# A change to a kernel

A Trainium2 kernel in Tile for eight cores. Each change is traced through the code before it is run; then its result is given, and at the end why.

## The inputs

From the reference program:

~~~python
D_MODEL = 1024
BATCH = 1
SEQ = 1024
DEPTH = 1
CHUNK = 64
N_MIXERS = 3
N_LAYERS_A = len(range(0, DEPTH, N_MIXERS))
N_LAYERS_B = len(range(1, DEPTH, N_MIXERS))
N_LAYERS_C = len(range(2, DEPTH, N_MIXERS))
RMS_EPS = 1e-6
D_FF = 4 * D_MODEL
CONV_W = 4
GDN_DK = 128
GDN_DV = 128
GDN_HEADS = D_MODEL // GDN_DK
GDN_QK = GDN_HEADS * GDN_DK
GDN_V = GDN_HEADS * GDN_DV
GDN_CONV_CH = 2 * GDN_QK + GDN_V
GDN_IN = GDN_CONV_CH + GDN_V + 2 * GDN_HEADS
S5_GROUP = 16
S5_GROUPS = D_MODEL // S5_GROUP
S5_STATE = 64
M2_INNER = 2 * D_MODEL
M2_HEAD_DIM = 64
M2_HEADS = M2_INNER // M2_HEAD_DIM
M2_GROUPS = 8
M2_HPG = M2_HEADS // M2_GROUPS
M2_STATE = 128
M2_BC = M2_GROUPS * M2_STATE
M2_CONV_CH = M2_INNER + 2 * M2_BC
M2_IN = M2_INNER + M2_CONV_CH + M2_HEADS
kernel_name = "hybrid_gdn_s5_ssd_trunk"
~~~

The reference program's inputs, by name, type and shape, before any split over the cores:

~~~text
x: bfloat16 [1, 1024, 1024]
norm_mix_g: bfloat16 [1, 1024]
norm_mlp_g: bfloat16 [1, 1024]
mlp_w1: bfloat16 [1, 1024, 4096]
mlp_w2: bfloat16 [1, 4096, 1024]
gdn_w_in: bfloat16 [1, 1024, 4112]
gdn_conv_w: bfloat16 [1, 4, 3072]
gdn_a_log: bfloat16 [1, 8]
gdn_dt_bias: bfloat16 [1, 8]
gdn_o_norm_g: bfloat16 [1, 128]
gdn_w_out: bfloat16 [1, 1024, 1024]
s5_w_in: bfloat16 [0, 1024, 1024]
s5_lam_re: bfloat16 [0, 64, 64]
s5_lam_im: bfloat16 [0, 64, 64]
s5_log_dt: bfloat16 [0, 64]
s5_b_re: bfloat16 [0, 64, 64, 16]
s5_b_im: bfloat16 [0, 64, 64, 16]
s5_c_re: bfloat16 [0, 64, 16, 64]
s5_c_im: bfloat16 [0, 64, 16, 64]
s5_d: bfloat16 [0, 1024]
s5_w_out: bfloat16 [0, 1024, 2048]
m2_w_in: bfloat16 [0, 1024, 6176]
m2_conv_w: bfloat16 [0, 4, 4096]
m2_conv_b: bfloat16 [0, 4096]
m2_dt_bias: bfloat16 [0, 32]
m2_a_log: bfloat16 [0, 32]
m2_d: bfloat16 [0, 32]
m2_norm_g: bfloat16 [0, 2048]
m2_w_out: bfloat16 [0, 2048, 1024]
final_norm_g: bfloat16 [1024]
~~~

## The kernel

This version passes the check below.

~~~python
import numpy as np
import ml_dtypes
import concourse.bass as bass
from concourse import mybir
from contextlib import ExitStack
BF = mybir.dt.bfloat16
F32 = mybir.dt.float32
AF = mybir.ActivationFunctionType
ALU = mybir.AluOpType
GROUPS = [list(range(8))]
SET_EXP = "natural_log_exp_and_others"
SET_SILU = "silu_and_others"
def input_shard_spec():
    return {}
def _consts():
    i = np.arange(128)
    bf = ml_dtypes.bfloat16
    ident = np.eye(128)
    r_, c_ = i[:, None], i[None, :]
    masks = []
    for lv in range(7):
        b = 1 << lv
        same2 = (r_ // (2 * b)) == (c_ // (2 * b))
        low = ((r_ // b) % 2 == 1) & ((c_ // b) % 2 == 0)
        m = -(same2 & low).astype(np.float64) - ident
        masks.append(m.T if lv == 0 else m)
    strict = np.where(c_ > r_, 0.0, -1e30)
    incl = np.where(c_ >= r_, 0.0, -1e30)
    cb = np.concatenate([ident] + masks + [strict, incl], axis=1).astype(bf)
    up = (r_ <= c_).astype(np.float32)
    cf = np.concatenate([up, np.ones((128, 128)), ident], axis=1).astype(np.float32)
    return cb, cf
def kernel(tc, ins, outs):
    nc = tc.nc
    out = outs[0]
    cb_np, cf_np = _consts()
    cb_d = nc.inline_tensor(cb_np, name="cb_tab")
    cf_d = nc.inline_tensor(cf_np, name="cf_tab")
    x2 = ins["x"][0]
    w_in = ins["gdn_w_in"][0].rearrange("(k p) c -> p k c", p=128)
    pid = nc.sync.partition_id()
    NOSYNC = mybir.DependencyInfo(mybir.DependencyClass.NoSync, mybir.DependencyReason.DATA)
    act_state = {"load": None, "users": []}
    def ins_of(h):
        return getattr(h, "ins", h)
    def use_set(name):
        ld = ins_of(nc.scalar.preload_act_table_set(name))
        for u in act_state["users"]:
            tc.add_manual_dep(ld, u.name, NOSYNC, reason="table order")
        act_state["load"], act_state["users"] = ld, []
    def act(out_, in_, func, **kw):
        i = ins_of(nc.scalar.activation(out_, in_, func, **kw))
        tc.add_manual_dep(i, act_state["load"].name, NOSYNC, reason="table order")
        act_state["users"].append(i)
    with ExitStack() as es:
        es.enter_context(nc.allow_non_contiguous_dma("small column loads"))
        es.enter_context(nc.allow_low_precision("bf16 operands"))
        P = lambda name, bufs=1: es.enter_context(tc.tile_pool(name=name, bufs=bufs))
        cpool = P("const")
        wpool = P("weights")
        pm_ = P("persist")
        tmp = P("tmp", 2)
        early_cm = tc.tile_pool(name="early", bufs=1, side="right")
        early = early_cm.__enter__()
        mid_cm = tc.tile_pool(name="mid", bufs=1)
        mid = mid_cm.__enter__()
        psp = es.enter_context(tc.tile_pool(name="ps", bufs=8, space=bass.MemoryType.PSUM))
        def ps(dt=F32):
            return psp.tile([128, 512 if dt == F32 else 1024], dt, name="ps", tag="ps")
        use_set(SET_EXP)
        cb = cpool.tile([128, 10 * 128], BF, name="cb")
        cf = cpool.tile([128, 384], F32, name="cf")
        nc.scalar.dma_start(cb[:, 0:128], cb_d[:, 0:128])
        xs = {}
        def load_x(c):
            xs[c] = early.tile([128, 1024], BF, name=f"xt{c}")
            nc.sync.dma_start(xs[c][:], x2[c * 128:(c + 1) * 128, :])
        wg = [early.tile([128, 8, 128 if s < 3 else 137], BF, name=f"wg{s}") for s in range(4)]
        def load_w(s):
            nc.sync.dma_start(wg[s][:, :, 0:128], w_in[:, :, bass.ds(pid * 128 + 1024 * s, 128)])
        rows = cpool.tile([28, 128], BF, name="rows")
        nc.gpsimd.dma_start(rows[12:20, :], ins["norm_mix_g"][0].rearrange("(k p) -> k p", p=128))
        nc.gpsimd.dma_start(rows[20:28, :], ins["norm_mlp_g"][0].rearrange("(k p) -> k p", p=128))
        load_x(0)
        load_x(1)
        load_x(2)
        load_x(3)
        for s in range(3):
            nc.sync.dma_start(rows[s * 4:(s + 1) * 4, :], ins["gdn_conv_w"][0][:, bass.ds(pid * 128 + 1024 * s, 128)])
        load_w(0)
        load_w(1)
        load_w(2)
        for c in range(4, 8):
            load_x(c)
        load_w(3)
        nc.sync.dma_start(wg[3][:, :, 128:137], w_in[:, :, bass.ds(pid + 4096, 9)])
        sc2 = cpool.tile([128, 2], BF, name="sc2")
        nc.sync.dma_start(sc2[:, 0:1], ins["gdn_a_log"][0:1, bass.ds(pid, 1)].to_broadcast([128, 1]))
        nc.sync.dma_start(sc2[:, 1:2], ins["gdn_dt_bias"][0:1, bass.ds(pid, 1)].to_broadcast([128, 1]))
        nc.sync.dma_start(cb[:, 128:1280], cb_d[:, 128:1280])
        nc.sync.dma_start(cf[:], cf_d[:, :])
        gor = cpool.tile([128, 128], BF, name="gor")
        nc.sync.dma_start(gor[:], ins["gdn_o_norm_g"][0:1, :].to_broadcast([128, 128]))
        xown = cpool.tile([128, 1024], BF, name="xown")
        nc.sync.dma_start(xown[:], x2[bass.ds(pid * 128, 128), :])
        wo = wpool.tile([128, 8, 1024], BF, name="wo")
        nc.sync.dma_start(wo[:], ins["gdn_w_out"][0].rearrange("(k p) c -> p k c", p=128))
        w1 = [wpool.tile([128, 8, 1024], BF, name=f"w1_{q}") for q in range(4)]
        w1v = ins["mlp_w1"][0].rearrange("(k p) c -> p k c", p=128)
        for q in range(4):
            nc.sync.dma_start(w1[q][:], w1v[:, :, q * 1024:(q + 1) * 1024])
        gfin = cpool.tile([128, 1024], BF, name="gfin")
        nc.sync.dma_start(gfin[:], ins["final_norm_g"].rearrange("(o d) -> o d", o=1).to_broadcast([128, 1024]))
        ident = cb[:, 0:128]
        lvm = [cb[:, 128 * (1 + l):128 * (2 + l)] for l in range(7)]
        negm = cb[:, 1024:1280]
        up = cf[:, 0:128]
        ones = cf[:, 128:256]
        identf = cf[:, 256:384]
        eps6 = cpool.tile([128, 1], F32, name="eps6")
        nc.vector.memset(eps6[:], 1e-6)
        eps128 = cpool.tile([128, 1], F32, name="eps128")
        nc.vector.memset(eps128[:], 128e-6)
        hot = cpool.tile([128, 128], BF, name="hot")
        nc.vector.memset(hot[:], 0.0)
        def warm(n):
            wp = ps()
            for i in range(n):
                nc.tensor.matmul(wp[:, 0:128], hot[:], hot[:], start=True, stop=True)
        warm(34)
        ssx = cpool.tile([128, 8], F32, name="ssx")
        rx = cpool.tile([128, 8], F32, name="rx")
        xT = early.tile([128, 8, 1024], BF, name="xT")
        rrow = early.tile([128, 1024], BF, name="rrow")
        pj = early.tile([128, 3, 1027], BF, name="pj")
        for s in range(3):
            nc.vector.memset(pj[:, s, 0:3], 0.0)
        cols = cpool.tile([128, 28], F32, name="cols")
        gmix = cpool.tile([128, 8], BF, name="gmix")
        gml = cols[:, 20:28]
        dg = cpool.tile([128, 12, 128], BF, name="dg")
        def columns():
            cp_ = ps()
            nc.tensor.matmul(cp_[:, 0:28], rows[:, :], cb[0:28, 0:28], start=True, stop=True)
            nc.vector.tensor_copy(cols[:], cp_[:, 0:28])
            nc.vector.tensor_copy(gmix[:], cols[:, 12:20])
            for j in range(12):
                nc.gpsimd.tensor_scalar(dg[:, j, :], ident, cols[:, j:j + 1], None, ALU.mult)
        def scale_w(s):
            nc.vector.tensor_tensor(wg[s][:], wg[s][:], gmix[:].unsqueeze(2).to_broadcast([128, 8, wg[s].shape[2]]), ALU.mult)
        def xpose(c):
            tp = ps(BF)
            for k in range(8):
                nc.tensor.transpose(tp[:, k * 128:(k + 1) * 128], xs[c][:, k * 128:(k + 1) * 128], ident)
            nc.vector.tensor_copy(xT[:, :, c * 128:(c + 1) * 128], tp[:].rearrange("p (k t) -> p k t", k=8))
            junk = tmp.tile([128, 1024], BF, name="junk")
            nc.scalar.activation(junk[:], xs[c][:], AF.Square, accum_out=ssx[:, c:c + 1])
        def xstat(hf):
            h = slice(hf * 4, hf * 4 + 4)
            lnx = tmp.tile([128, 4], F32, name="lnx")
            act(lnx[:], ssx[:, h], AF.Ln, bias=eps6[:], scale=1.0 / 1024)
            act(rx[:, h], lnx[:], AF.Exp, scale=-0.5)
            rb = tmp.tile([128, 4], BF, name="rb")
            nc.vector.tensor_copy(rb[:], rx[:, h])
            rp = ps()
            for cc in range(4):
                nc.tensor.matmul(rp[:, cc * 128:(cc + 1) * 128], rb[:, cc:cc + 1].to_broadcast([128, 128]), ident,
                                 start=True, stop=True)
            nc.vector.tensor_copy(rrow[:, hf * 512:(hf + 1) * 512], rp[:])
        sg = pm_.tile([128, 8, 128], BF, name="sg")
        zz = cpool.tile([128, 8, 2], F32, name="zz")
        qkv = pm_.tile([128, 8, 384], BF, name="qkv")
        dtb0 = cpool.tile([128, 2], F32, name="dtb0")
        ea = cpool.tile([128, 1], F32, name="ea")
        pps = {}
        def proj(hf, s):
            ts = slice(hf * 512, hf * 512 + 512)
            if hf == 0:
                scale_w(s)
            pp = ps()
            for k in range(8):
                nc.tensor.matmul(pp[:], wg[s][:, k, :], xT[:, k, ts], start=(k == 0), stop=(k == 7))
            pps[(hf, s)] = pp
        def projx(hf, s):
            ts = slice(hf * 512, hf * 512 + 512)
            nc.vector.tensor_tensor(pj[:, s, 3 + hf * 512:3 + hf * 512 + 512], pps[(hf, s)][:], rrow[:, ts], ALU.mult)
        def conv(c):
            cp = ps()
            for s in range(3):
                for t in range(4):
                    nc.tensor.matmul(cp[:, s * 128:(s + 1) * 128], pj[:, s, c * 128 + t:c * 128 + t + 128],
                                     dg[:, s * 4 + t, :], start=(t == 0), stop=(t == 3))
            act(qkv[:, c, :], cp[:, 0:384], AF.Silu)
        GP = {}
        def gate(c):
            gp = ps()
            for k in range(8):
                nc.tensor.matmul(gp[:, 0:137], xT[:, k, c * 128:(c + 1) * 128], wg[3][:, k, :],
                                 start=(k == 0), stop=(k == 7))
            GP[c] = gp
            nc.vector.scalar_tensor_tensor(zz[:, c, :], gp[:, 128:137:8], rx[:, c:c + 1], dtb0[:], ALU.mult, ALU.add)
        def gate_silu(c):
            act(sg[:, c, :], GP[c][:, 0:128], AF.Silu, scale=rx[:, c:c + 1])
        f2 = lambda t: t.rearrange("p c t -> p (c t)")
        nke = mid.tile([128, 8, 128], BF, name="nke")
        qe = mid.tile([128, 8, 128], BF, name="qe")
        ss = cpool.tile([128, 8, 2], F32, name="ss")
        eEX = [cpool.tile([128, 16], F32, name=f"eEX{h}") for h in range(2)]
        trT = [mid.tile([128, 2, 2, 128], BF, name=f"trT{g}") for g in range(4)]
        dT = [mid.tile([128, 2, 2, 128], BF, name=f"dT{g}") for g in range(4)]
        aq = [mid.tile([128, 2, 3, 128], BF, name=f"aq{g}") for g in range(4)]
        def trk(gi):
            tp = ps(BF)
            for cc in range(2):
                for s in range(2):
                    nc.tensor.transpose(tp[:, (cc * 2 + s) * 128:(cc * 2 + s + 1) * 128],
                                        qkv[:, gi * 2 + cc, s * 128:(s + 1) * 128], ident)
            nc.vector.tensor_copy(trT[gi][:].rearrange("p c s t -> p (c s t)"), tp[:, 0:512])
        def norms(c):
            for s in range(2):
                j2 = tmp.tile([128, 128], BF, name="j2")
                qk = qkv[:, c, s * 128:(s + 1) * 128]
                nc.vector.scalar_tensor_tensor(j2[:], qk, 1.0, qk, ALU.mult, ALU.mult, accum_out=ss[:, c, s:s + 1])
        D = [dict() for _ in range(2)]
        T4 = lambda n, w=4: tmp.tile([128, w], F32, name=n)
        T8 = lambda n, w=8: cpool.tile([128, w], F32, name=n)
        lnb, GG, g = T8("lnb"), T8("GG", 16), T8("g")
        def decay_sums():
            az = cpool.tile([128, 8, 2], F32, name="az")
            nc.vector.scalar_tensor_tensor(az[:], zz[:], -1.0, zz[:], ALU.mult, ALU.max)
            act(az[:], az[:], AF.Exp, scale=-1.0)
            l1 = cpool.tile([128, 8, 2], F32, name="l1")
            act(l1[:], az[:], AF.Ln, bias=1.0)
            spa = T8("spa")
            nc.vector.scalar_tensor_tensor(spa[:], zz[:, :, 0], 0.0, l1[:, :, 0], ALU.max, ALU.add)
            nc.vector.tensor_scalar(g[:], spa[:], ea[:], -1.0, ALU.mult, ALU.mult)
            nc.vector.scalar_tensor_tensor(lnb[:], zz[:, :, 1], 0.0, l1[:, :, 1], ALU.min, ALU.subtract)
        def cumsum():
            gps = ps()
            nc.tensor.matmul(gps[:, 0:8], up, g[:], start=True, stop=True)
            nc.tensor.matmul(gps[:, 8:16], ones, g[:], start=True, stop=True)
            nc.vector.tensor_copy(GG[:], gps[:, 0:16])
        def scalars(hf):
            hs = slice(hf * 4, hf * 4 + 4)
            h8 = slice(8 + hf * 4, 12 + hf * 4)
            lss = tmp.tile([128, 4, 2], F32, name="lss")
            act(lss[:, :, 0], ss[:, hs, 0], AF.Ln, bias=eps128[:], scale=128.0)
            act(lss[:, :, 1], ss[:, hs, 1], AF.Ln, bias=eps6[:])
            EX = T4("EX", 16)
            nc.vector.scalar_tensor_tensor(EX[:, 0:8].rearrange("p (c s) -> p c s", s=2), lss[:], -0.5,
                                           GG[:, hs].unsqueeze(2).to_broadcast([128, 4, 2]), ALU.mult, ALU.add)
            t1, nb = T4("t1"), T4("nb")
            nc.vector.scalar_tensor_tensor(t1[:], lss[:, :, 1], -0.5, lnb[:, hs], ALU.mult, ALU.add)
            nc.vector.tensor_tensor(nb[:], t1[:], GG[:, hs], ALU.subtract)
            nc.vector.tensor_tensor(EX[:, 8:12], nb[:], GG[:, h8], ALU.add)
            nc.vector.tensor_copy(EX[:, 12:16], GG[:, h8])
            D[hf].update(EX=EX, nb=nb)
        def decay(gi):
            hf, c2 = gi // 2, gi % 2
            EX, nb = D[hf]["EX"], D[hf]["nb"]
            ap_ = ps()
            for cc in range(2):
                for s in range(2):
                    nc.tensor.matmul(ap_[:, cc * 256 + s * 128:cc * 256 + (s + 1) * 128], trT[gi][:, cc, 1, :],
                                     trT[gi][:, cc, 1 - s, :], start=True, stop=True)
            for cc in range(2):
                gr = ps()
                lc = c2 * 2 + cc
                nc.tensor.matmul(gr[:, 0:256], ident, negm, start=True, stop=False)
                for s in range(2):
                    nc.tensor.matmul(gr[:, s * 128:(s + 1) * 128],
                                     EX[:, lc * 2 + 1 - s:lc * 2 + 2 - s].to_broadcast([128, 128]), identf,
                                     start=False, stop=(s == 1))
                act(dT[gi][:, cc, :, :].rearrange("p s t -> p (s t)"), gr[:, 0:256], AF.Exp, bias=nb[:, lc:lc + 1])
                nc.vector.tensor_tensor(aq[gi][:, cc, 0:2, :], ap_[:, cc * 256:cc * 256 + 256].rearrange("p (s t) -> p s t", s=2),
                                        dT[gi][:, cc, :, :], ALU.mult)
                nc.vector.tensor_tensor(aq[gi][:, cc, 0, :], aq[gi][:, cc, 0, :], ident, ALU.subtract)
        def tokscale(hf):
            e = eEX[hf]
            hs = slice(hf * 4, hf * 4 + 4)
            act(e[:], D[hf]["EX"][:], AF.Exp)
            for lc in range(4):
                c = hf * 4 + lc
                q_, k_ = qkv[:, c, 0:128], qkv[:, c, 128:256]
                nc.gpsimd.tensor_scalar(nke[:, c, :], k_, e[:, lc * 2 + 1:lc * 2 + 2], -1.0, ALU.mult, ALU.mult)
                nc.gpsimd.tensor_scalar(aq[c // 2][:, c % 2, 2, :], k_, e[:, 8 + lc:9 + lc], None, ALU.mult)
                nc.gpsimd.tensor_scalar(qe[:, c, :], q_, e[:, lc * 2:lc * 2 + 1], None, ALU.mult)
            nc.gpsimd.tensor_tensor(sg[:, hs, :], sg[:, hs, :], gor[:].unsqueeze(1).to_broadcast([128, 4, 128]), ALU.mult)
        TX, Y1 = {}, {}
        def A_of(c, j):
            return aq[c // 2][:, c % 2, j, :]
        def newTX(u):
            n = len(u)
            return mid.tile([128, n, 2, 128], BF, name=f"TX{n}", tag=f"TX{n}", bufs=4 if n == 2 else 8)
        bcu = lambda m, n: m.unsqueeze(1).to_broadcast([128, n, 128])
        def inv_start(u):
            n = len(u)
            t = newTX(u)
            av = aq[u[0] // 2][:, u[0] % 2:u[0] % 2 + n, 0, :]
            nc.vector.tensor_tensor(t[:, :, 1, :], av, bcu(lvm[0], n), ALU.mult)
            tp = ps(BF)
            for i in range(n):
                nc.tensor.transpose(tp[:, i * 128:(i + 1) * 128], t[:, i, 1, :], ident)
            nc.scalar.copy(t[:, :, 0, :], tp[:, 0:128 * n].rearrange("p (c t) -> p c t", c=n))
            TX[u] = t
        def inv_y(u, l):
            n = len(u)
            yp = ps()
            for i, c in enumerate(u):
                nc.tensor.matmul(yp[:, i * 128:(i + 1) * 128], A_of(c, 0), TX[u][:, i, 0, :], start=True, stop=True)
            y1 = tmp.tile([128, n, 128], BF, name=f"y{n}", tag=f"y{n}", bufs=4)
            nc.vector.tensor_tensor(y1[:], yp[:, 0:128 * n].rearrange("p (c t) -> p c t", c=n), bcu(lvm[l], n), ALU.mult)
            Y1[u] = y1
        def inv_z(u, l):
            n = len(u)
            t, y1 = TX[u], Y1[u]
            zp = ps()
            nt = newTX(u)
            for i in range(n):
                if l < 6:
                    nc.tensor.matmul(zp[:, i * 256:i * 256 + 128], t[:, i, 1, :], y1[:, i, :], start=True, stop=True)
                nc.tensor.matmul(zp[:, i * 256 + 128:i * 256 + 256], y1[:, i, :], t[:, i, 1, :], start=True, stop=True)
            if l < 6:
                nc.scalar.copy(nt[:].rearrange("p c s t -> p (c s t)"), zp[:, 0:256 * n])
            else:
                nc.scalar.copy(nt[:, :, 1, :], zp[:, 0:256 * n].rearrange("p (c s t) -> p c s t", c=n, s=2)[:, :, 1, :])
            TX[u] = nt
        uw = [mid.tile([128, 256], BF, name=f"uw{c}") for c in range(8)]
        mr = [mid.tile([128, 256], BF, name=f"mr{c}") for c in range(8)]
        def solve_u(u):
            for i, c in enumerate(u):
                t = TX[u][:, i, 1, :]
                up_ = ps()
                nc.tensor.matmul(up_[:, 0:128], t, qkv[:, c, 256:384], start=True, stop=True)
                nc.tensor.matmul(up_[:, 128:256], t, nke[:, c, :], start=True, stop=True)
                nc.scalar.copy(uw[c][:], up_[:, 0:256])
        def solve_m(u):
            for i, c in enumerate(u):
                mp = ps()
                nc.tensor.matmul(mp[:, 0:256], uw[c][:, 128:256],
                                 aq[c // 2][:, c % 2, 1:3, :].rearrange("p s t -> p (s t)"), start=True, stop=False)
                nc.tensor.matmul(mp[:, 0:128], qe[:, c, :], ident, start=False, stop=True)
                nc.vector.tensor_copy(mr[c][:], mp[:, 0:256])
        send = mid.tile([128, 8, 128], BF, name="send")
        so = cpool.tile([128, 8], F32, name="so")
        ro = cpool.tile([128, 8], F32, name="ro")
        S, OP, OG = {}, {}, {}
        def scan_s(c):
            sp_ = ps()
            nc.tensor.matmul(sp_[:, 0:128], A_of(c, 2), uw[c][:, 0:128], start=True, stop=(c == 0))
            if c:
                nc.tensor.matmul(sp_[:, 0:128], mr[c][:, 128:256], S[c - 1][:], start=False, stop=True)
            S[c] = tmp.tile([128, 128], BF, name="S", tag="S", bufs=3)
            if c:
                nc.vector.scalar_tensor_tensor(S[c][:], S[c - 1][:], eEX[c // 4][:, 12 + c % 4:13 + c % 4], sp_[:, 0:128],
                                               ALU.mult, ALU.add)
            else:
                nc.vector.tensor_copy(S[c][:], sp_[:, 0:128])
        def scan_o(c):
            op = OP[c] = ps()
            nc.tensor.matmul(op[:, 0:128], A_of(c, 1), uw[c][:, 0:128], start=True, stop=(c == 0))
            if c:
                nc.tensor.matmul(op[:, 0:128], mr[c][:, 0:128], S[c - 1][:], start=False, stop=True)
            jk = tmp.tile([128, 128], BF, name="jk")
            nc.scalar.activation(jk[:], op[:, 0:128], AF.Square, accum_out=so[:, c:c + 1])
            lo = tmp.tile([128, 1], F32, name="lo")
            act(lo[:], so[:, c:c + 1], AF.Ln, bias=eps6[:], scale=1.0 / 128)
            act(ro[:, c:c + 1], lo[:], AF.Exp, scale=-0.5)
        def scan_g(c):
            og = OG[c] = tmp.tile([128, 128], BF, name="og", tag="og", bufs=3)
            nc.vector.scalar_tensor_tensor(og[:], OP[c][:, 0:128], ro[:, c:c + 1], sg[:, c, :], ALU.mult, ALU.mult)
        def scan_t(c):
            tp = ps(BF)
            nc.tensor.transpose(tp[:, 0:128], OG[c][:], ident)
            nc.scalar.copy(send[:, c, :], tp[:, 0:128])
        for c in range(4):
            xpose(c)
        columns()
        xstat(0)
        for s in range(3):
            proj(0, s)
            projx(0, s)
        for c in range(4, 8):
            xpose(c)
        xstat(1)
        act(ea[:], sc2[:, 0:1], AF.Exp)
        nc.vector.memset(dtb0[:, 1:2], 0.0)
        nc.vector.tensor_copy(dtb0[:, 0:1], sc2[:, 1:2])
        scale_w(3)
        for c in range(8):
            gate(c)
        decay_sums()
        use_set(SET_SILU)
        for c in range(8):
            gate_silu(c)
        for c in range(4):
            conv(c)
            norms(c)
        cumsum()
        use_set(SET_EXP)
        proj(1, 0)
        projx(1, 0)
        trk(0)
        trk(1)
        proj(1, 1)
        scalars(0)
        projx(1, 1)
        proj(1, 2)
        projx(1, 2)
        decay(0)
        decay(1)
        tokscale(0)
        use_set(SET_SILU)
        U0, U1 = (0, 1), (2, 3)
        conv(4)
        norms(4)
        inv_start(U0)
        inv_start(U1)
        conv(5)
        norms(5)
        inv_y(U0, 1)
        inv_y(U1, 1)
        conv(6)
        norms(6)
        inv_z(U0, 1)
        inv_z(U1, 1)
        conv(7)
        norms(7)
        inv_y(U0, 2)
        inv_y(U1, 2)
        use_set(SET_EXP)
        trk(2)
        trk(3)
        inv_z(U0, 2)
        inv_z(U1, 2)
        scalars(1)
        for l in range(3, 7):
            inv_y(U0, l)
            inv_y(U1, l)
            if l == 3:
                decay(2)
            if l == 4:
                decay(3)
                tokscale(1)
            inv_z(U0, l)
            inv_z(U1, l)
        early_cm.__exit__(None, None, None)
        w2v = ins["mlp_w2"][0].rearrange("(k p) c -> p k c", p=128)
        w2 = []
        def load_w2(pool, q):
            t = pool.tile([128, 4, 1024], BF, name=f"w2_{q}")
            nc.sync.dma_start(t[:], w2v[:, q * 4:(q + 1) * 4, :])
            w2.append(t)
        w2a = es.enter_context(tc.tile_pool(name="w2a", bufs=1, reuse_waits="tile", side="right"))
        for q in range(5):
            load_w2(w2a, q)
        solve_u(U0)
        solve_u(U1)
        units = [(4,), (5,), (6,), (7,)]
        for u in units:
            inv_start(u)
        fill = [lambda: solve_m(U0), lambda: (scan_s(0), scan_o(0), solve_m(U1)), lambda: (scan_s(1), scan_o(1), scan_g(0)),
                lambda: (scan_s(2), scan_o(2), scan_g(1), scan_t(0)), lambda: (scan_s(3), scan_o(3), scan_g(2), scan_t(1)),
                lambda: (scan_g(3), scan_t(2))]
        for l in range(1, 7):
            for u in units:
                inv_y(u, l)
            fill[l - 1]()
            for u in units:
                inv_z(u, l)
        scan_t(3)
        for u in units:
            solve_u(u)
        for u in units:
            solve_m(u)
        for c in range(4, 8):
            if c < 7:
                scan_s(c)
            scan_o(c)
            if c >= 5:
                scan_g(c - 1)
            if c >= 6:
                scan_t(c - 2)
        scan_g(7)
        scan_t(6)
        scan_t(7)
        warm(40)
        oall = pm_.tile([128, 8, 128], BF, name="oall")
        with tc.collective(replica_groups=GROUPS, shared_outs=[oall[:]], sems=1) as cc:
            (recv,) = cc.sems
            inc = cc.remote_dma_broadcast_einops(oall[:], send[:], remote_sem=recv, rearrange="R p S t -> S p R t")
            cc.wait_inc(recv, inc, acquire=[oall[:]])
        mid_cm.__exit__(None, None, None)
        big = es.enter_context(tc.tile_pool(name="late", bufs=1, reuse_waits="tile"))
        for q in range(5, 8):
            load_w2(big, q)
        h1 = big.tile([128, 1024], F32, name="h1")
        h1b = big.tile([128, 1024], BF, name="h1b")
        s1 = cpool.tile([128, 4], F32, name="s1")
        hT = big.tile([128, 8, 128], BF, name="hT")
        for n in range(2):
            sl = slice(n * 512, (n + 1) * 512)
            po = ps()
            nc.tensor.matmul(po[:], ident, xown[:, sl], start=True, stop=False)
            for h in range(8):
                nc.tensor.matmul(po[:], oall[:, h, :], wo[:, h, sl], start=False, stop=(h == 7))
            for m in range(2):
                nc.vector.tensor_copy(h1b[:, n * 512 + m * 256:n * 512 + (m + 1) * 256], po[:, m * 256:(m + 1) * 256])
            nc.scalar.copy(h1[:, sl], po[:])
            tp = ps(BF)
            for j in range(4):
                k = n * 4 + j
                nc.tensor.transpose(tp[:, j * 128:(j + 1) * 128], h1b[:, k * 128:(k + 1) * 128], ident)
            for j in range(4):
                k = n * 4 + j
                if j % 2:
                    nc.scalar.activation(hT[:, k, :], tp[:, j * 128:(j + 1) * 128], AF.Copy, scale=gml[:, k:k + 1])
                else:
                    nc.vector.tensor_scalar(hT[:, k, :], tp[:, j * 128:(j + 1) * 128], gml[:, k:k + 1], None, ALU.mult)
        jb = tmp.tile([128, 1024], BF, name="junk")
        nc.scalar.activation(jb[:], h1[:], AF.Square, accum_out=s1[:, 0:1])
        act(s1[:, 1:2], s1[:, 0:1], AF.Ln, bias=eps6[:], scale=1.0 / 1024)
        act(s1[:, 2:3], s1[:, 1:2], AF.Exp, scale=-1.0)
        hid = big.tile([128, 32, 128], BF, name="hid")
        for q in range(8):
            pm = ps()
            for f in range(4):
                for k in range(8):
                    c0 = (q % 2) * 512 + f * 128
                    nc.tensor.matmul(pm[:, f * 128:(f + 1) * 128], w1[q // 2][:, k, c0:c0 + 128], hT[:, k, :],
                                     start=(k == 0), stop=(k == 7))
            r = tmp.tile([128, 512], BF, name="r")
            nc.scalar.activation(r[:], pm[:], AF.Relu)
            hv = f2(hid[:, q * 4:q * 4 + 4, :])
            nc.vector.tensor_tensor(hv, r[:], r[:], ALU.mult)
        h2 = big.tile([128, 1024], F32, name="h2")
        h2g = big.tile([128, 1024], F32, name="h2g")
        fo = big.tile([128, 1024], BF, name="fo")
        s2 = cpool.tile([128, 5], F32, name="s2")
        for n in range(2):
            sl = slice(n * 512, (n + 1) * 512)
            p2 = ps()
            for f in range(32):
                nc.tensor.matmul(p2[:], hid[:, f, :], w2[f // 4][:, f % 4, sl], start=(f == 0), stop=(f == 31))
            nc.vector.scalar_tensor_tensor(h2[:, sl], p2[:], s1[:, 2:3], h1[:, sl], ALU.mult, ALU.add)
            jb2 = tmp.tile([128, 1024], BF, name="junk")
            nc.scalar.activation(jb2[:, 0:512], h2[:, sl], AF.Square, accum_out=s2[:, n:n + 1])
            nc.vector.tensor_tensor(h2g[:, sl], h2[:, sl], gfin[:, sl], ALU.mult)
        nc.vector.tensor_tensor(s2[:, 2:3], s2[:, 0:1], s2[:, 1:2], ALU.add)
        act(s2[:, 3:4], s2[:, 2:3], AF.Ln, bias=eps6[:], scale=1.0 / 1024)
        act(s2[:, 4:5], s2[:, 3:4], AF.Exp, scale=-0.5)
        nc.scalar.mul(fo[:, 0:512], h2g[:, 0:512], s2[:, 4:5])
        nc.vector.tensor_scalar(fo[:, 512:1024], h2g[:, 512:1024], s2[:, 4:5], None, ALU.mult)
        fall = w1[0]
        with tc.collective(replica_groups=GROUPS, shared_outs=[fall[:]], sems=1) as cc:
            (recv,) = cc.sems
            inc = cc.remote_dma_broadcast_einops(fall[:], fo[:], remote_sem=recv, repeat="R p f -> S p R f")
            cc.wait_inc(recv, inc, acquire=[fall[:]])
        nc.sync.dma_start(out[0].rearrange("(r p) d -> p r d", p=128), fall[:])
~~~

## The check

Each version is built for the chip and then run in the instruction-level simulator with its race detector on. The run must end, and the outputs must be finite and agree with the reference within bounds. A version can fail by a data race, a semaphore race, a deadlock, NaN or inf, wrong values, a read of memory that it has not written, or a refusal by the build. The simulator fills memory that was never written with NaN and refuses most reads of bytes that still belong to an earlier tile. Tile gives a tile its slot at its first write; tiles of one tag take their slots in the order in which the code first writes them, while other ready work may be reordered; a deadlock over slots is found when the kernel is built.

## Change 1, to the kernel above

~~~diff
--- before.py
+++ after.py
@@ -39,6 +39,7 @@
     x2 = ins["x"][0]
     w_in = ins["gdn_w_in"][0].rearrange("(k p) c -> p k c", p=128)
     pid = nc.sync.partition_id()
+    SYNC = mybir.DependencyInfo(mybir.DependencyClass.Sync, mybir.DependencyReason.DATA)
     NOSYNC = mybir.DependencyInfo(mybir.DependencyClass.NoSync, mybir.DependencyReason.DATA)
     act_state = {"load": None, "users": []}
     def ins_of(h):
@@ -79,8 +80,8 @@
         def load_w(s):
             nc.sync.dma_start(wg[s][:, :, 0:128], w_in[:, :, bass.ds(pid * 128 + 1024 * s, 128)])
         rows = cpool.tile([28, 128], BF, name="rows")
-        nc.gpsimd.dma_start(rows[12:20, :], ins["norm_mix_g"][0].rearrange("(k p) -> k p", p=128))
-        nc.gpsimd.dma_start(rows[20:28, :], ins["norm_mlp_g"][0].rearrange("(k p) -> k p", p=128))
+        nc.sync.dma_start(rows[12:20, :], ins["norm_mix_g"][0].rearrange("(k p) -> k p", p=128))
+        nc.sync.dma_start(rows[20:28, :], ins["norm_mlp_g"][0].rearrange("(k p) -> k p", p=128))
         load_x(0)
         load_x(1)
         load_x(2)
@@ -147,7 +148,11 @@
             for j in range(12):
                 nc.gpsimd.tensor_scalar(dg[:, j, :], ident, cols[:, j:j + 1], None, ALU.mult)
         def scale_w(s):
-            nc.vector.tensor_tensor(wg[s][:], wg[s][:], gmix[:].unsqueeze(2).to_broadcast([128, 8, wg[s].shape[2]]), ALU.mult)
+            if s == 1:
+                for k in range(8):
+                    nc.scalar.activation(wg[s][:, k, :], wg[s][:, k, :], AF.Copy, scale=cols[:, 12 + k:13 + k])
+            else:
+                nc.vector.tensor_tensor(wg[s][:], wg[s][:], gmix[:].unsqueeze(2).to_broadcast([128, 8, wg[s].shape[2]]), ALU.mult)
         def xpose(c):
             tp = ps(BF)
             for k in range(8):
@@ -175,8 +180,6 @@
         pps = {}
         def proj(hf, s):
             ts = slice(hf * 512, hf * 512 + 512)
-            if hf == 0:
-                scale_w(s)
             pp = ps()
             for k in range(8):
                 nc.tensor.matmul(pp[:], wg[s][:, k, :], xT[:, k, ts], start=(k == 0), stop=(k == 7))
@@ -191,16 +194,17 @@
                     nc.tensor.matmul(cp[:, s * 128:(s + 1) * 128], pj[:, s, c * 128 + t:c * 128 + t + 128],
                                      dg[:, s * 4 + t, :], start=(t == 0), stop=(t == 3))
             act(qkv[:, c, :], cp[:, 0:384], AF.Silu)
-        GP = {}
+        graw = early.tile([128, 8, 137], F32, name="graw")
         def gate(c):
             gp = ps()
             for k in range(8):
                 nc.tensor.matmul(gp[:, 0:137], xT[:, k, c * 128:(c + 1) * 128], wg[3][:, k, :],
                                  start=(k == 0), stop=(k == 7))
-            GP[c] = gp
-            nc.vector.scalar_tensor_tensor(zz[:, c, :], gp[:, 128:137:8], rx[:, c:c + 1], dtb0[:], ALU.mult, ALU.add)
-        def gate_silu(c):
-            act(sg[:, c, :], GP[c][:, 0:128], AF.Silu, scale=rx[:, c:c + 1])
+            nc.vector.tensor_scalar(graw[:, c, :], gp[:, 0:137], rx[:, c:c + 1], None, ALU.mult)
+        def gate_silu(hf):
+            hs = slice(hf * 4, hf * 4 + 4)
+            act(sg[:, hs, :], graw[:, hs, 0:128], AF.Silu)
+            nc.gpsimd.tensor_tensor(sg[:, hs, :], sg[:, hs, :], gor[:].unsqueeze(1).to_broadcast([128, 4, 128]), ALU.mult)
         f2 = lambda t: t.rearrange("p c t -> p (c t)")
         nke = mid.tile([128, 8, 128], BF, name="nke")
         qe = mid.tile([128, 8, 128], BF, name="qe")
@@ -227,6 +231,7 @@
         lnb, GG, g = T8("lnb"), T8("GG", 16), T8("g")
         def decay_sums():
             az = cpool.tile([128, 8, 2], F32, name="az")
+            nc.vector.tensor_tensor(zz[:], graw[:, :, 128:137:8], dtb0[:].unsqueeze(1).to_broadcast([128, 8, 2]), ALU.add)
             nc.vector.scalar_tensor_tensor(az[:], zz[:], -1.0, zz[:], ALU.mult, ALU.max)
             act(az[:], az[:], AF.Exp, scale=-1.0)
             l1 = cpool.tile([128, 8, 2], F32, name="l1")
@@ -285,7 +290,6 @@
                 nc.gpsimd.tensor_scalar(nke[:, c, :], k_, e[:, lc * 2 + 1:lc * 2 + 2], -1.0, ALU.mult, ALU.mult)
                 nc.gpsimd.tensor_scalar(aq[c // 2][:, c % 2, 2, :], k_, e[:, 8 + lc:9 + lc], None, ALU.mult)
                 nc.gpsimd.tensor_scalar(qe[:, c, :], q_, e[:, lc * 2:lc * 2 + 1], None, ALU.mult)
-            nc.gpsimd.tensor_tensor(sg[:, hs, :], sg[:, hs, :], gor[:].unsqueeze(1).to_broadcast([128, 4, 128]), ALU.mult)
         TX, Y1 = {}, {}
         def A_of(c, j):
             return aq[c // 2][:, c % 2, j, :]
@@ -321,7 +325,7 @@
                     nc.tensor.matmul(zp[:, i * 256:i * 256 + 128], t[:, i, 1, :], y1[:, i, :], start=True, stop=True)
                 nc.tensor.matmul(zp[:, i * 256 + 128:i * 256 + 256], y1[:, i, :], t[:, i, 1, :], start=True, stop=True)
             if l < 6:
-                nc.scalar.copy(nt[:].rearrange("p c s t -> p (c s t)"), zp[:, 0:256 * n])
+                (nc.vector.tensor_copy if u == (7,) else nc.scalar.copy)(nt[:].rearrange("p c s t -> p (c s t)"), zp[:, 0:256 * n])
             else:
                 nc.scalar.copy(nt[:, :, 1, :], zp[:, 0:256 * n].rearrange("p (c s t) -> p c s t", c=n, s=2)[:, :, 1, :])
             TX[u] = nt
@@ -357,64 +361,78 @@
             else:
                 nc.vector.tensor_copy(S[c][:], sp_[:, 0:128])
         def scan_o(c):
-            op = OP[c] = ps()
-            nc.tensor.matmul(op[:, 0:128], A_of(c, 1), uw[c][:, 0:128], start=True, stop=(c == 0))
+            if c % 4 == 0:
+                OP[c // 4] = ps()
+            op = OP[c // 4][:, (c % 4) * 128:(c % 4 + 1) * 128]
+            nc.tensor.matmul(op, A_of(c, 1), uw[c][:, 0:128], start=True, stop=(c == 0))
             if c:
-                nc.tensor.matmul(op[:, 0:128], mr[c][:, 0:128], S[c - 1][:], start=False, stop=True)
+                nc.tensor.matmul(op, mr[c][:, 0:128], S[c - 1][:], start=False, stop=True)
             jk = tmp.tile([128, 128], BF, name="jk")
-            nc.scalar.activation(jk[:], op[:, 0:128], AF.Square, accum_out=so[:, c:c + 1])
-            lo = tmp.tile([128, 1], F32, name="lo")
-            act(lo[:], so[:, c:c + 1], AF.Ln, bias=eps6[:], scale=1.0 / 128)
-            act(ro[:, c:c + 1], lo[:], AF.Exp, scale=-0.5)
+            nc.scalar.activation(jk[:], op, AF.Square, accum_out=so[:, c:c + 1])
+        def scan_n(a, b):
+            lo = tmp.tile([128, 4], F32, name="lo")
+            act(lo[:, 0:b - a], so[:, a:b], AF.Ln, bias=eps6[:], scale=1.0 / 128)
+            act(ro[:, a:b], lo[:, 0:b - a], AF.Exp, scale=-0.5)
         def scan_g(c):
-            og = OG[c] = tmp.tile([128, 128], BF, name="og", tag="og", bufs=3)
-            nc.vector.scalar_tensor_tensor(og[:], OP[c][:, 0:128], ro[:, c:c + 1], sg[:, c, :], ALU.mult, ALU.mult)
-        def scan_t(c):
+            og = OG[c] = tmp.tile([128, 128], BF, name="og", tag="og", bufs=4)
+            nc.vector.scalar_tensor_tensor(og[:], OP[c // 4][:, (c % 4) * 128:(c % 4 + 1) * 128], ro[:, c:c + 1], sg[:, c, :],
+                                           ALU.mult, ALU.mult)
+        def scan_t(a, b):
             tp = ps(BF)
-            nc.tensor.transpose(tp[:, 0:128], OG[c][:], ident)
-            nc.scalar.copy(send[:, c, :], tp[:, 0:128])
+            n = b - a
+            for c in range(a, b):
+                nc.tensor.transpose(tp[:, (c - a) * 128:(c - a + 1) * 128], OG[c][:], ident)
+            nc.vector.tensor_copy(send[:, a:b, :].rearrange("p c t -> p (c t)"), tp[:, 0:128 * n])
+        U0, U1 = (0, 1), (2, 3)
+        units = [(4,), (5,), (6,), (7,)]
         for c in range(4):
             xpose(c)
         columns()
+        warm(10)
+        scale_w(0)
         xstat(0)
-        for s in range(3):
-            proj(0, s)
-            projx(0, s)
-        for c in range(4, 8):
-            xpose(c)
+        proj(0, 0)
+        scale_w(1)
+        scale_w(2)
+        proj(0, 1)
+        projx(0, 0)
+        xpose(4)
+        xpose(5)
+        projx(0, 1)
+        proj(0, 2)
+        xpose(6)
+        xpose(7)
+        projx(0, 2)
         xstat(1)
         act(ea[:], sc2[:, 0:1], AF.Exp)
+        use_set(SET_SILU)
+        for c in range(4):
+            conv(c)
+            norms(c)
         nc.vector.memset(dtb0[:, 1:2], 0.0)
         nc.vector.tensor_copy(dtb0[:, 0:1], sc2[:, 1:2])
         scale_w(3)
         for c in range(8):
             gate(c)
+        use_set(SET_EXP)
         decay_sums()
-        use_set(SET_SILU)
-        for c in range(8):
-            gate_silu(c)
-        for c in range(4):
-            conv(c)
-            norms(c)
-        cumsum()
-        use_set(SET_EXP)
         proj(1, 0)
         projx(1, 0)
         trk(0)
         trk(1)
+        cumsum()
         proj(1, 1)
         scalars(0)
         projx(1, 1)
-        proj(1, 2)
-        projx(1, 2)
         decay(0)
         decay(1)
         tokscale(0)
+        proj(1, 2)
+        projx(1, 2)
         use_set(SET_SILU)
-        U0, U1 = (0, 1), (2, 3)
+        inv_start(U0)
         conv(4)
         norms(4)
-        inv_start(U0)
         inv_start(U1)
         conv(5)
         norms(5)
@@ -426,6 +444,8 @@
         inv_z(U1, 1)
         conv(7)
         norms(7)
+        gate_silu(0)
+        gate_silu(1)
         inv_y(U0, 2)
         inv_y(U1, 2)
         use_set(SET_EXP)
@@ -434,57 +454,70 @@
         inv_z(U0, 2)
         inv_z(U1, 2)
         scalars(1)
-        for l in range(3, 7):
-            inv_y(U0, l)
-            inv_y(U1, l)
-            if l == 3:
-                decay(2)
-            if l == 4:
-                decay(3)
-                tokscale(1)
-            inv_z(U0, l)
-            inv_z(U1, l)
+        inv_y(U0, 3)
+        inv_y(U1, 3)
+        decay(2)
+        inv_z(U0, 3)
+        inv_z(U1, 3)
+        decay(3)
+        tokscale(1)
         early_cm.__exit__(None, None, None)
         w2v = ins["mlp_w2"][0].rearrange("(k p) c -> p k c", p=128)
         w2 = []
-        def load_w2(pool, q):
+        def load_w2(pool, q, after=None):
             t = pool.tile([128, 4, 1024], BF, name=f"w2_{q}")
-            nc.sync.dma_start(t[:], w2v[:, q * 4:(q + 1) * 4, :])
+            i = ins_of(nc.sync.dma_start(t[:], w2v[:, q * 4:(q + 1) * 4, :]))
+            if after is not None:
+                tc.add_manual_dep(i, after.name, SYNC, reason="keeps the queues free for the exchange")
             w2.append(t)
         w2a = es.enter_context(tc.tile_pool(name="w2a", bufs=1, reuse_waits="tile", side="right"))
         for q in range(5):
             load_w2(w2a, q)
-        solve_u(U0)
-        solve_u(U1)
-        units = [(4,), (5,), (6,), (7,)]
         for u in units:
             inv_start(u)
-        fill = [lambda: solve_m(U0), lambda: (scan_s(0), scan_o(0), solve_m(U1)), lambda: (scan_s(1), scan_o(1), scan_g(0)),
-                lambda: (scan_s(2), scan_o(2), scan_g(1), scan_t(0)), lambda: (scan_s(3), scan_o(3), scan_g(2), scan_t(1)),
-                lambda: (scan_g(3), scan_t(2))]
         for l in range(1, 7):
+            if l <= 3:
+                inv_y(U0, l + 3)
+                inv_y(U1, l + 3)
             for u in units:
                 inv_y(u, l)
-            fill[l - 1]()
+            if l <= 3:
+                inv_z(U0, l + 3)
+                inv_z(U1, l + 3)
             for u in units:
                 inv_z(u, l)
-        scan_t(3)
+            if l == 3:
+                solve_u(U0)
+                solve_u(U1)
+            if l == 4:
+                solve_m(U0)
+                solve_m(U1)
+                scan_s(0)
+                scan_o(0)
+            if l == 5:
+                scan_s(1)
+                scan_o(1)
+                scan_s(2)
         for u in units:
             solve_u(u)
-        for u in units:
-            solve_m(u)
+        scan_o(2)
+        scan_s(3)
+        scan_o(3)
         for c in range(4, 8):
+            solve_m((c,))
             if c < 7:
                 scan_s(c)
             scan_o(c)
-            if c >= 5:
-                scan_g(c - 1)
-            if c >= 6:
-                scan_t(c - 2)
-        scan_g(7)
-        scan_t(6)
-        scan_t(7)
-        warm(40)
+            if c == 4:
+                scan_n(0, 4)
+        for c in range(4):
+            scan_g(c)
+        scan_n(4, 8)
+        scan_t(0, 4)
+        for c in range(4, 8):
+            scan_g(c)
+        scan_t(4, 8)
+        warm(50)
         oall = pm_.tile([128, 8, 128], BF, name="oall")
         with tc.collective(replica_groups=GROUPS, shared_outs=[oall[:]], sems=1) as cc:
             (recv,) = cc.sems
@@ -492,8 +525,6 @@
             cc.wait_inc(recv, inc, acquire=[oall[:]])
         mid_cm.__exit__(None, None, None)
         big = es.enter_context(tc.tile_pool(name="late", bufs=1, reuse_waits="tile"))
-        for q in range(5, 8):
-            load_w2(big, q)
         h1 = big.tile([128, 1024], F32, name="h1")
         h1b = big.tile([128, 1024], BF, name="h1b")
         s1 = cpool.tile([128, 4], F32, name="s1")
@@ -503,7 +534,10 @@
             po = ps()
             nc.tensor.matmul(po[:], ident, xown[:, sl], start=True, stop=False)
             for h in range(8):
-                nc.tensor.matmul(po[:], oall[:, h, :], wo[:, h, sl], start=False, stop=(h == 7))
+                mm = ins_of(nc.tensor.matmul(po[:], oall[:, h, :], wo[:, h, sl], start=False, stop=(h == 7)))
+            if n == 0:
+                for q in range(5, 8):
+                    load_w2(big, q, mm)
             for m in range(2):
                 nc.vector.tensor_copy(h1b[:, n * 512 + m * 256:n * 512 + (m + 1) * 256], po[:, m * 256:(m + 1) * 256])
             nc.scalar.copy(h1[:, sl], po[:])
~~~

### Trace

Step 1. The hunks, in order.
- `SYNC` is a new dependency object.
- The two `rows` DMAs move from gpsimd to sync.
- `scale_w(1)` becomes eight ScalarE copies, and `scale_w` leaves `proj`.
- `gate` writes a new `graw` tile (early pool) in place of held PSUM tiles. `gate_silu` works on half the chunks and takes over the `gor` product.
- `decay_sums` forms `zz`.
- `inv_z` for unit (7,) evacuates on VectorE.
- `scan_o` packs four chunks into one bank, `scan_n` is new, `og` has 4 slots, and `scan_t` is batched.
- The main sequence is reordered.
- `w2_5` to `w2_7` load after a matmul.

Step 2. Weights. Is each `wg[s]` scaled exactly once before use? `scale_w(0)` precedes `proj(0, 0)`, `scale_w(1)` and `scale_w(2)` precede `proj(0, 1)`, and `scale_w(3)` precedes the `gate` loop. `proj(1, s)` reads the same scaled tiles. The ScalarE form uses `cols[:, 12 + k:13 + k]`, the columns that `gmix` copies. `columns()` runs before all of these. Copy is a filler function in every table set, as the ScalarE page of the Trainium skill says, so no table order is needed.

Step 3. `pj`. `conv(3)` reads up to column 384+3+128 = 515; `projx(0, s)` fills 3 to 515, and all three calls precede `conv(0)`. `conv(4)` needs columns from 512 on: `projx(1, 2)` now comes after `tokscale(0)`, still ahead of `conv(4)`. `rrow` for half 1 comes from `xstat(1)`, earlier than `proj(1, 0)`.

Step 4. Gates. `graw[:, c, :]` gets all 137 columns times `rx`. `zz` takes `graw[:, :, 128:137:8]`, columns 128 and 136, shape [128, 8, 2], plus `dtb0` broadcast. That equals the old product and sum. `dtb0` is written before the loop, and `ea` before `use_set(SET_SILU)`. `gate_silu(0)` and `gate_silu(1)` read columns 0 to 127 before `early_cm.__exit__`. The product with `gor` is removed from `tokscale`, so it happens once, on SBUF operands that GpSimd may touch. PSUM improves: eight held `GP` banks disappear.

Step 5. Table order. `conv(0..3)` lie under SILU. `decay_sums`, `scalars(0)`, `decay` and `tokscale(0)` lie under EXP. `conv(4..7)` and both `gate_silu` calls lie under SILU, and the rest lies under EXP. Every Silu, Exp and Ln passes through `act`. `cumsum` now follows `trk(1)` but precedes `scalars(0)`, the first reader of `GG`.

Step 6. Space. `graw` adds 8·137·4 = 4384 bytes. Per-partition sums with 32-byte padding: const 13088, weights 81920, persist 10240, tmp 12544 (with `og` at 1024), early 53728, mid 36864. The total is 208384, against about 208 KiB. The margin is about 4,400 bytes. After both exits: 117792 + `w2a` 40960 + late 51200 = 209952, which also fits.

Step 7. Inversion. U0 and U1 run level 3 before the early exit, and levels 4, 5, 6 as `l + 3` for l = 1, 2, 3. `solve_u` follows at l = 3 after `inv_z(U0, 6)`. `TX2` has 4 slots: at each `inv_z` the two current tiles and two new ones, and the older pair has no further reader. `TX1` has 8 for four units likewise. `y2` and `y1` are separate tags with 4 slots each. At level 6 only slot 1 of `nt` is written, and `solve_u` reads only slot 1. The VectorE copy for (7,) reads one PSUM operand, 256 columns, and writes bf16 to SBUF, which is legal.

Step 8. Can the packed `OP` bank lose a partial sum? In `scan_o(1)` the first matmul has `start=True`, which clears the bits of the whole bank, and the second adds into columns 128 to 255. Chunk 0's data stays, since only bits are cleared and its group is closed. The danger would be `scan_o(2)`'s start matmul slipping between chunk 1's two matmuls. Between them in code stands `nc.scalar.activation(jk[:], op, AF.Square, ...)`, which reads the bank after chunk 1's second matmul. Tile serializes accesses of two engines to one bank within a tensor, so chunk 2's start waits for that read. This also excludes a collision between ScalarE and TensorE. `scan_g(0..3)` reads on VectorE after `scan_o(3)`, and `scan_o(4)` opens a fresh tile.

Step 9. Scan order. `solve_m(U0)` and `solve_m(U1)` at l = 4 follow `solve_u`, so `mr[1..3]` exist. S has 3 slots: S[3] takes S[0]'s slot, whose readers `scan_s(1)` and `scan_o(1)` come before. S[4] takes S[1]'s, read last by `scan_o(2)`. S[6] takes S[3]'s, read by `scan_s(4)` and `scan_o(4)`. For c = 4, `solve_m((4,))` precedes `scan_s(4)`, and `uw[4..7]` are solved before. `scan_n(0, 4)` comes after `so[:, 0:4]` is complete, `scan_n(4, 8)` after `scan_o(7)`.

Step 10. Slots. `og` holds chunks 0 to 3, `scan_t(0, 4)` reads all four, then `scan_g(4..7)` refills: no cycle. In PSUM, `OP[0]` and `OP[1]` together hold two of 8 banks until their `scan_g`, while the `solve_m` and `scan_s` tiles turn over in the other six. Early on, at most three `pps` tiles are held, and each release needs only `rrow`, already produced by `xstat`. `scan_t` writes 4·128 bf16 columns of a 1024-column tile, and `send[:, a:b, :]` flattens contiguously, so both halves of `send` are filled.

Step 11. Late loads. `tc.add_manual_dep(i, after.name, SYNC, ...)` has the argument order of the passing calls, later instruction first. `mm` is the last matmul of n = 0. It does not read `w2`, so no cycle arises. The list order stays 5, 6, 7, ahead of the `w2[f // 4]` reads. Whether `DependencyClass.Sync` exists under that name is not printed. Tiles of `late` over old `mid` bytes remain tracked by Tile.

Step 12. No fault was met in the steps above. The riskiest new access is the shared `OP` bank, closed by the Square read between successive groups. The residual risks are the unprinted `Sync` name and the margin of about 4,400 bytes. The forecast is a pass.

Verdict before the run: it passes the check (chance of passing: 88 in 100).

### Result

The version passed the check.

## Why change 1 passed

A near version read memory that it had not written, or went out of bounds:

~~~text
concourse.bass_interp.WorkerFailure: Worker process crashed during simulation: 1 (exit code 1), 2 (exit code 1), 3 (exit code 1), 4 (exit code 1), 5 (exit code 1), 6 (exit code 1), 7 (exit code 1), 8 (exit code 1)
Worker 1 raised RuntimeError: Attempt to read data for sbuf tensor sg_225 (id: 41) accessed memory that's uninitialized
(The other workers' errors are in this exception's `raised`, and on stderr.)
~~~

From that version to this one:

~~~diff
--- before.py
+++ after.py
@@ -205,4 +205,5 @@
             hs = slice(hf * 4, hf * 4 + 4)
             act(sg[:, hs, :], graw[:, hs, 0:128], AF.Silu)
+            nc.gpsimd.tensor_tensor(sg[:, hs, :], sg[:, hs, :], gor[:].unsqueeze(1).to_broadcast([128, 4, 128]), ALU.mult)
         f2 = lambda t: t.rearrange("p c t -> p (c t)")
         nke = mid.tile([128, 8, 128], BF, name="nke")
@@ -290,5 +291,4 @@
                 nc.gpsimd.tensor_scalar(aq[c // 2][:, c % 2, 2, :], k_, e[:, 8 + lc:9 + lc], None, ALU.mult)
                 nc.gpsimd.tensor_scalar(qe[:, c, :], q_, e[:, lc * 2:lc * 2 + 1], None, ALU.mult)
-            nc.gpsimd.tensor_tensor(sg[:, hs, :], sg[:, hs, :], gor[:].unsqueeze(1).to_broadcast([128, 4, 128]), ALU.mult)
         TX, Y1 = {}, {}
         def A_of(c, j):
~~~

The version holds because each read of `sg` follows its write in code order. The change moves the gate's Silu late: `gate_silu(0)` and `gate_silu(1)` now stand after `norms(7)`, while `tokscale(0)` stays earlier, before `conv(4)`. In the kernel before the change the Silu calls came before `tokscale(0)`, and that order protected the product there.

The near version kept `nc.gpsimd.tensor_tensor(sg[:, hs, :], sg[:, hs, :], gor...)` at the end of `tokscale`. With `hf` = 0 it reads chunks 0 to 3 of `sg`, which no instruction has written yet. Its message names this tile: "Attempt to read data for sbuf tensor sg_225 ... accessed memory that's uninitialized". The message does not name the instruction. The code does: `sg` is read only by this product and by `scan_g`, every `scan_g` stands after both `gate_silu` calls, and the two versions differ only in where this line stands. `tokscale(1)` stands after both Silu calls and would have found its half written.

Here the product directly follows `act(sg[:, hs, :], graw[:, hs, 0:128], AF.Silu)` on the same slice, so it reads what that line wrote, and `scan_g` reads `sg` only later. The rule comes from the check's text and the message: a version can fail by a read of memory that it has not written, as the near version did by this product's read. Dependencies are taken from the accesses as traced, so a read placed before its first write has nothing to wait for.

On a chip. No chip run of this version is shown, and a pass in the simulator leaves that open.

The trace in hindsight. The forecast was right. Step 4 met the deciding point: it noted that the product had left `tokscale` and found that it "happens once". It did not ask why the place mattered, namely that `tokscale(0)` now precedes both `gate_silu` calls. Step 12 ranked the shared `OP` bank above it.

Recounting step 6 gives the same 208384 and 209952 bytes. Step 10's "at most three `pps` tiles" is a loose bound: code order holds two, after `proj(0, 1)`.

Step 11 left the name `DependencyClass.Sync` open, and the completed build and run settle it. The margin of about 4,400 bytes is settled too. Step 11's claim that `late` tiles over `mid` bytes are tracked rested on Tile, not on a printed line.

To carry over. When a tile's first write is moved later in a reordering, find every in-place update of that tile inside other helpers, and check that each helper's first call still comes after the write.
